# A change to a kernel

A Trainium2 kernel in Tile. Each change is traced through the code before it is run; then its result is given, and at the end why.

## The inputs

From the reference program:

~~~python
D_MODEL = 1024
BATCH = 1
SEQ = 256
DEPTH = 2
N_MIXERS = 4
F32 = jnp.float32
ROPE_THETA = 10000.0
DEEPNORM_ALPHA = (2.0 * DEPTH) ** 0.25
DEEPNORM_BETA = (8.0 * DEPTH) ** -0.25
LN_EPS = 1e-5
NEG_INF = -1e30
D_FF = ((8 * D_MODEL + 3 * 256 - 1) // (3 * 256)) * 256
RWKV_HEAD_DIM = 64
RWKV_HEADS = D_MODEL // RWKV_HEAD_DIM
RWKV_LORA_DECAY = 64
RWKV_LORA_ICLR = 64
RWKV_LORA_GATE = 128
RWKV_GN_EPS = 64e-5
GDN_HEAD_DIM = 128
GDN_HEADS = D_MODEL // GDN_HEAD_DIM
GDN_CONV = 4
GDN_CHUNK = 64
GDN_QKV = 3 * GDN_HEADS * GDN_HEAD_DIM
GDN_PROJ = 4 * GDN_HEADS * GDN_HEAD_DIM + 2 * GDN_HEADS
DIFF_HEADS = 8
DIFF_HEAD_DIM = D_MODEL // (2 * DIFF_HEADS)
ATTN_Q_BLOCK = 128
SWA_HEAD_DIM = 64
SWA_Q_HEADS = D_MODEL // SWA_HEAD_DIM
SWA_KV_HEADS = SWA_Q_HEADS // 8
SWA_WINDOW = 128
SWA_QKV = (SWA_Q_HEADS + 2 * SWA_KV_HEADS) * SWA_HEAD_DIM
N_META = 16
BLOCK = 128
SSD_HEADS = 8
SSD_HEAD_DIM = 64
SSD_D = SSD_HEADS * SSD_HEAD_DIM
SSD_GROUPS = 2
SSD_STATE = 64
def setup_inputs(seed=0):
    out = dict(first_inputs(seed))
    for name, value in second_inputs(seed + 1).items():
        if name != "x":
            out[name + "_2"] = value
    return out
def setup_inputs(seed=0):
    import zlib
    import numpy as np
    out = dict(_drawn_inputs(seed))
    spreads = {}
    factors = {'rwkv_w1': 8.0,
     'rwkv_w2': 8.0,
     'rwkv_a0': 5.752,
     'rwkv_k_k': 4.178,
     'rwkv_gn_g': 8.0,
     'rwkv_gn_b': 8.0,
     'gdn_norm_g': 8.0,
     'conv_b_2': 6.205,
     'd_skip_2': 8.0,
     'ssd_norm_g_2': 7.804,
     'fox_f_b_2': 27.984,
     'mla_q_norm_g_2': 8.0,
     'mla_kv_norm_g_2': 8.0}
    for name, (base, spread) in spreads.items():
        noise = np.random.default_rng([zlib.crc32(name.encode()), seed]).standard_normal(out[name].shape)
        drawn = base * np.exp(spread * noise) if base else spread * noise
        out[name] = jnp.asarray(drawn.astype(out[name].dtype))
    for name, factor in factors.items():
        out[name] = (out[name] * factor).astype(out[name].dtype)
    return out
~~~

## The kernel

This version passes the check below. Parts that the changes do not touch are left out, as marked.

~~~python
import math
from itertools import islice
from contextlib import ExitStack, contextmanager, nullcontext
import numpy as np
import concourse.bass as bass
import concourse.tile as tile
from concourse import mybir
from concourse.bass import ts
F32 = mybir.dt.float32
F32R = mybir.dt.float32r
AF = mybir.ActivationFunctionType
ALU = mybir.AluOpType
# ... lines 13 to 15 left out
NCH = 8
NFF = 22
# ... lines 18 to 20 left out
class Net:
# ... lines 22 to 67 left out
    def split(self, pool, name, src, T, tag=None):
        tag = tag or name
        h = pool.tile([128, T], F32R, name=name + "h", tag=tag + "h")
        l = pool.tile([128, T], F32R, name=name + "l", tag=tag + "l")
        self.split_to(h, l, src)
        return h, l
    def raw(self, name, g, n=1024, col=0):
        r = self.rawp.tile([128, n], F32, name="wr", padded_shape=[128, 1024])
        with self.tc.issue_after(self.first) if self.first is not None else nullcontext():
# ... lines 77 to 86 left out
    def wblock(self, name, g, kc=NCH):
        tiles = [self.weight(name, g * ((kc + 7) // 8) + i, min(8, kc - 8 * i) * 128) for i in range((kc + 7) // 8)]
        def f(k):
            h, l = tiles[k // 8]
            return h[:, ts(k % 8, 128)], l[:, ts(k % 8, 128)]
        return f
    def project(self, name, blocks, xs, T, per, cut=lambda g: 0):
        mm = self.nc.tensor.matmul
        nxt, late = self.wblock(name, blocks[0][0]), None
        for i, (g, done) in enumerate(blocks):
            w = nxt
            if i + 1 < len(blocks):
                nxt = self.wblock(name, blocks[i + 1][0])
            t0 = cut(g)
            o = self.ps("pj", T - t0)
            c = 0
            for k in range(NCH):
                wh, wl = w(k)
                for a, b in ((wh, xs[k][0]), (wh, xs[k][1]), (wl, xs[k][0])):
                    mm(o, a, b[:, t0:], start=(c == 0), stop=(c == 23))
                    c += 1
                    if c % per == 0 and c < 24:
                        if late:
                            late()
                            late = None
                        yield
            late = done(o)
            yield
        if late:
            late()
    def mm3(self, outs, ws, xs, kfirst=False, order=None):
        mm = self.nc.tensor.matmul
        K = len(xs)
        order = list(order if order is not None else range(K))
        if kfirst:
            for i, k in enumerate(order):
                for o, w in zip(outs, ws):
                    wh, wl = w(k)
                    mm(o, wh, xs[k][0], start=(i == 0), stop=False)
                    mm(o, wl, xs[k][0], start=False, stop=False)
            for o, w in zip(outs, ws):
                for i, k in enumerate(order):
                    mm(o, w(k)[0], xs[k][1], start=False, stop=(i == K - 1))
        else:
            for o, w in zip(outs, ws):
                for i, k in enumerate(order):
                    wh, wl = w(k)
                    mm(o, wh, xs[k][0], start=(i == 0), stop=False)
                    mm(o, wh, xs[k][1], start=False, stop=False)
                for i, k in enumerate(order):
                    mm(o, w(k)[1], xs[k][0], start=False, stop=(i == K - 1))
    def lnexp(self, after=None):
        with self.tc.issue_after(after.ins) if after is not None else nullcontext():
            self.nc.scalar.preload_act_table_set("natural_log_exp_and_others")
    def layer_norm(self, psums, xs, scale, eps, g, b, T, t_, split=None, front=None, slow=True, direct=0):
        nc, ap = self.nc, self.actp
        d = []
        mean = self.ps("S", T)
        msq = self.ps("S", T)
        q = [None] * NCH
        def squares(k):
            q[k] = t_("q")
            nc.scalar.activation(q[k], d[k], AF.Square)
            for i, (ps, a, t) in enumerate(((mean, sa, d), (msq, qa, q))):
                if i < direct:
                    nc.tensor.matmul(ps, self.ones1k, t[k], start=(k == 0), stop=(k == NCH - 1))
                elif 0 < k < NCH - 1:
                    nc.vector.tensor_tensor(a, t[0] if k == 1 else a, t[k], op=ADD)
        sa, qa, m0 = t_("sa"), t_("qa"), t_("m0")
        for k in range(NCH):
            ps = psums(k)
            if k == 1:
                m0p = self.ps("pt", T)
                nc.tensor.matmul(m0p, self.ones1k, d[0], start=True, stop=True)
                nc.scalar.activation(m0, m0p, AF.Copy, scale=8.0)
                nc.vector.tensor_tensor(d[0], d[0], m0, op=SUB)
                for i in range(1, NCH if slow else 1):
                    nc.vector.tensor_tensor(xs[i], xs[i], m0, op=SUB)
                squares(0)
            r = ap.tile([128, T], F32, name=f"r{k}", padded_shape=[128, T2])
            nc.vector.scalar_tensor_tensor(r, ps, scale(k) if callable(scale) else scale, xs[k], op0=MUL, op1=ADD)
            d.append(r)
            if k:
                if not slow:
                    nc.vector.tensor_tensor(r, r, m0, op=SUB)
                squares(k)
        for ps, a, b_ in ((mean, sa, d[-1]), (msq, qa, q[-1]))[direct:]:
            nc.tensor.matmul(ps, self.ones1k, a, start=True, stop=False)
            nc.tensor.matmul(ps, self.ones1k, b_, start=False, stop=True)
        for _ in range(self.keep):
            nc.tensor.matmul(self.ps("pt", T), self.ones1k, d[-1], start=True, stop=True)
        m2, v, R = t_("m2"), t_("v"), t_("y")
        nc.scalar.activation(m2, mean, AF.Square)
        nc.vector.scalar_tensor_tensor(v, msq, eps, m2, op0=ADD, op1=SUB)
        nc.scalar.activation(v, v, AF.Ln)
        nc.scalar.activation(R, v, AF.Exp, scale=-0.5)
        sub = lambda k: nc.vector.tensor_tensor(d[k], d[k], mean, op=SUB)
        for k in range(4):
            sub(k)
        xn, sp = [], []
        f = META if front is not None else 0
        gs, bs = split or (g, b)
        def parts(k):
            nc.vector.tensor_tensor(sp[k][1][:, f:], u[k], sp[k][0][:, f:].bitcast(F32), op=SUB)
            if f:
                nc.vector.tensor_tensor(sp[k][1][:, :f], front[:, k], sp[k][0][:, :f].bitcast(F32), op=SUB)
        u = []
        for k in range(NCH):
            nc.vector.tensor_tensor(d[k], d[k], R, op=MUL)
            if k < 4:
                sub(k + 4)
            xn.append(ap.tile([128, f + T], F32, name=f"x{k}", padded_shape=[128, T2]))
            if split is not None:
                sp.append([ap.tile([128, f + T], F32R, name=f"s{k}{q}", padded_shape=[128, T2]) for q in "hl"])
                if f:
                    nc.scalar.copy(sp[k][0][:, :f], front[:, k])
                nc.scalar.activation(sp[k][0][:, f:], d[k], AF.Identity, scale=gs(k), bias=bs(k))
                u.append(t_("u") if split else xn[k][:, f:])
                nc.scalar.activation(u[k], d[k], AF.Identity, scale=gs(k), bias=bs(k))
                if k > 1:
                    parts(k - 2)
            else:
                nc.scalar.activation(xn[k], d[k], AF.Identity, scale=g(k), bias=b(k))
            if f:
                nc.gpsimd.tensor_copy(xn[k][:, :f], front[:, k])
        if split is not None:
# ... lines 213 to 220 stand in the diff
        with (self.psum(pj=5, S=2, pt=1) if own_psum else nullcontext()), self.tc.tile_pool(name="hid", bufs=1) as hp, self.tc.tile_pool(name="ft", bufs=2) as fp:
            hs = []
            def evac(gp, up, j):
                sg = fp.tile([128, T], F32, name="sg")
                self.last = nc.scalar.activation(sg, gp, AF.Silu)
                hh = fp.tile([128, T], F32, name="hh")
                nc.vector.tensor_tensor(hh, sg, up, op=MUL)
                hs.append(self.split(hp, f"h{j}", hh, T))
            for j in range(0, NFF, 2):
                ws = [self.wblock(wi, 2 * j + q) for q in range(4)]
                outs = [self.ps("pj", T) for _ in range(4)]
                self.mm3(outs, ws, sp, kfirst=(j == 0))
# ... lines 233 to 243 stand in the diff
class Second:
    def __init__(self, net, cst):
        self.n = net
        nc, cp, I = net.nc, net.cp, net.I
        self.mask = cst.tile([128, 3, T2], F32, name="amask")
        nc.sync.dma_start(self.mask, I["amask"])
        self.rope = cst.tile([128, 2, T2], F32, name="rope")
        nc.sync.dma_start(self.rope, I["rope"])
        self.tri = cst.tile([128, 128], F32, name="tri")
        nc.sync.dma_start(self.tri, I["tri"])
        self.ones = cst.tile([128, T2], F32, name="onest")
        nc.vector.memset(self.ones, 1.0)
        self.o256 = cst.tile([128, 128], F32, name="o256")
        nc.vector.memset(self.o256, 1.0 / 256)
        self.o128 = cst.tile([128, 128], F32, name="o128")
        nc.vector.memset(self.o128, 1.0 / 128)
        self.nid = cst.tile([64, 64], F32, name="nid")
        nc.vector.tensor_scalar(self.nid, net.ident[0:64, 0:64], -1.0, None, op0=MUL)
        self.identR = cst.tile([128, 128], F32R, name="identR")
        nc.scalar.copy(self.identR, net.ident)
    def rsq(self, y, ms, eps):
        nc = self.n.nc
        nc.scalar.activation(y, ms, AF.Ln, bias=self.n.consts[eps])
        nc.scalar.activation(y, y, AF.Exp, scale=-0.5)
        return y
    def mixer(self, l, xs, sp, f0):
        n, nc, P = self.n, self.n.nc, self.n.P
        T, TQ = T2, T2 - f0
        tc = self.n.tc
        with ExitStack() as es:
            es.enter_context(n.psum(pj=2, pt=1, yp=1, bc=1, S=2, sy=1))
            kp = es.enter_context(tc.tile_pool(name="mk", bufs=1))
            tp = es.enter_context(tc.tile_pool(name="mt", bufs=2))
            win = f"w_in{l}"
            kt = lambda name, w=T, dt=F32: kp.tile([128, w], dt, name=name)
            tt_ = lambda name, w=T, bufs=1: tp.tile([128, w], F32, name=name, bufs=bufs)
            pj = lambda: n.ps("pj", T)
            mm = nc.tensor.matmul
            outs = [n.ps(t, T) for t in ("pj", "pj", "yp", "bc")]
            n.mm3(outs, [n.wblock(win, i) for i in range(4)], sp, kfirst=True)
            pa, pckv, pB, pC = outs
            cum = kt("cum")
            cumh = kp.tile([64, T], F32R, name="cumh")
            cuml = kp.tile([64, T], F32R, name="cuml")
            tokq = kp.tile([128, 3, 8], F32, name="tokq")
            toks = kp.tile([128, 3, 72], F32, name="toks")
            K = kp.tile([128, 4, T], F32, name="mlaK")
            Q = kp.tile([128, 4, T], F32, name="mlaQ")
            def gates():
                mcol = kp.tile([64, 1], F32, name="mcol")
                nc.scalar.activation(mcol, P(f"alog{l}")[0:64], AF.Exp)
                nc.vector.tensor_scalar(mcol, mcol, -1.0, None, op0=MUL)
                z = tt_("spz")[0:64]
                nc.vector.tensor_scalar(z, pa[0:64], P(f"fab{l}")[0:64], P("sgn")[0:64], op0=ADD, op1=MUL)
                kr1 = tt_("kr1", bufs=2)
                kr2 = tt_("kr2", bufs=2)
                nc.vector.tensor_tensor(kr1[64:96], pa[64:96], self.rope[64:96, 0], op=MUL)
                nc.vector.tensor_tensor(kr2[64:96], pa[96:128], self.rope[96:128, 0], op=MUL)
                e = tt_("spe")[0:64]
                nc.scalar.activation(e, z, AF.Abs)
                nc.scalar.activation(e, e, AF.Exp, scale=-1.0)
                lw = tt_("kr1", bufs=2)[0:64]
                nc.scalar.activation(lw, e, AF.Ln, bias=1.0)
                nc.vector.tensor_tensor(K[64:96, 0], kr1[64:96], kr2[64:96], op=ADD)
                for h in range(1, 4):
                    nc.scalar.copy(K[64:96, h], K[64:96, 0])
                yield
                w1 = tt_("kr2", bufs=2)[0:64]
# ... lines 312 to 323 left out
                for i, (t0, tn) in enumerate(FQT[1:]):
# ... lines 325 to 328 left out
                for i, (t0, tn) in enumerate(STT):
# ... lines 330 to 339 left out
            def rms_in(chunks, ones, g, name, tags, out, w=T):
# ... lines 341 to 350 left out
                for i, q in enumerate(sq):
# ... lines 352 to 354 left out
                for i, r in enumerate(raws):
                    nc.vector.scalar_tensor_tensor(r, r, g(i), y, op0=MUL, op1=MUL)
                    out.append(n.split(kp, f"{name}{i}", r, w, tag=tags[i]))
# ... lines 358 to 381 left out
            def take_v(c):
                def done(o):
# ... lines 384 to 386 left out
                    for i, (t0, tn) in enumerate(FQT):
# ... lines 388 to 394 left out
            def heads():
# ... lines 396 to 403 left out
                for i, (t0, tn) in enumerate(FQT):
# ... lines 405 to 427 left out
            def states():
# ... lines 429 to 434 left out
                for g in range(2):
                    row = []
                    r = slice(64 * g, 64 * g + 64)
                    for i, (s0, sn) in enumerate(STT):
                        ps = n.ps("sy", T - s0)
                        mm(ps[:sn], Bn[r, s0:s0 + sn], Cn[r, s0:T], start=True, stop=True)
                        c = kp.tile([128, T - s0], F32, name=f"cb{g}_{i}")
# ... lines 442 to 449 left out
            def attend(c, q, k, v, fox):
# ... lines 451 to 453 left out
                def score(hh, i):
# ... lines 455 to 460 left out
                    S = n.ps("S", T)
# ... lines 462 to 479 left out
                    nc.scalar.activation(t[:qn, :kn], t[:qn, :kn], AF.Exp, scale=-1.0, bias=mn[:qn, 0:1], accum_out=mn[:qn, 1:2])
# ... lines 481 to 509 left out
                for u in range(len(units) + 2):
# ... lines 511 to 516 left out
                    if u == len(units) + 1:
                        key = (4 if fox else 6) + c
                        ys[key] = n.split(kp, f"yo{key}", yp[:, f0:], TQ)
# ... lines 520 to 536 left out
            def ssd():
                for i, (s0, sn) in enumerate(STT):
# ... lines 539 to 554 left out
                for c in range(4):
                    yp = n.ps("sy", T)
                    ysum[c] = kt(f"ys{c}")[:, :TQ]
                    for hh in range(2):
                        h = 2 * c + hh
                        bc = bcast(h)
                        for i, (s0, sn) in enumerate(STT):
# ... lines 562 to 579 left out
            def norms(gidx):
# ... lines 581 to 588 left out
                for e_ in range(2):
                    c = 2 * gidx + e_
                    nc.vector.scalar_tensor_tensor(ysum[c], ysum[c], P(f"ssdg{l}", c), y, op0=MUL, op1=MUL)
                    ys[c] = n.split(kp, f"yo{c}", ysum[c], TQ)
            def chain(*gens):
                for g in gens:
                    yield from g
            def when(ready, gen):
                while not ready():
                    yield
                yield from gen()
            have = set()
            def marked(i, done):
                def f(o):
                    done(o)
                    have.add(i)
                return f
            blocks = [(4, pcq.append), (5, pcq.append)] + [(12 + c, take_x(c)) for c in range(4)] + fox_blocks[0] + fox_blocks[1] + [(16 + c, take_z(c)) for c in range(4)]
            blocks = [(g, marked(g, done)) for g, done in blocks]
            run_spread((gates(), 6, 0, 0.142), (latents(), 7, 0, 0.15), (states(), 10, 0.088, 0.409), (when(lambda: len(cqn) > 1, heads), 9, 0.15, 0.3),
                       (n.project(win, blocks, sp, T, 8, lambda g: f0 if g in (4, 5, 6, 7) or g > 15 else 0), 384 // 8, 0, 1),
                       (chain(when(lambda: "q" in have, lambda: mla(0)), mla(1), when(lambda: 10 in have, lambda: fox(0)), when(lambda: 11 in have, lambda: fox(1))), 24 if f0 else 28, 0.307, 0.874),
                       (when(lambda: 15 in have and "s" in have, ssd), 33, 0.565, 0.919))
            order = [6, 7, 4, 0, 1, 5, 2, 3]
            xin = [ys[k] for k in range(8)]
            got, ahead = {}, []
            def out(k):
                if k not in got:
                    m = 4 if k == 0 else 2
                    outs = [n.ps(t, TQ) for t in ("pj", "pj", "yp", "bc")[:m]]
                    ws = ahead.pop() if ahead else [n.wblock(f"w_out{l}", k + i) for i in range(m)]
                    for a, b in ((0, 5), (5, 8)) if k == 0 else ((0, 8),):
                        for o, w in zip(outs, ws):
                            for i in range(a, b):
                                wh, wl = w(order[i])
                                h, lo = xin[order[i]]
                                mm(o, wh, h, start=(i == 0), stop=False)
                                mm(o, wh, lo, start=False, stop=False)
                                mm(o, wl, h, start=False, stop=(i == 7))
                    if k + m < NCH:
                        ahead.append([n.wblock(f"w_out{l}", k + m + i) for i in range(2)])
                    got.update({k + i: o for i, o in enumerate(outs)})
                return got[k]
            return n.layer_norm(out, [x[:, f0:] for x in xs], ISQ2, 0.5e-5, lambda k: P(f"ln2_g{l}", k), lambda k: P(f"ln2_b{l}", k), TQ,
                                lambda nm: tp.tile([128, TQ], F32, padded_shape=[128, T], name=nm, tag={"m0": "spz", "sa": "kr1", "qa": "kr2", "q": "rq", "m2": "spe", "v": "ckb", "y": "ckb"}[nm],
                                                   bufs=2 if nm not in ("m0", "m2") else 1), (), slow=False)
    def layer(self, l, xs, sp, last):
        n, P = self.n, self.n.P
        T = T2
        xs, sp = n.ffn(f"ffn1_in{l}", f"ffn1_out{l}", xs, sp, 0.5 * ISQ2, 0.5e-5,
                       lambda k: P(f"ln1_g{l}", k), lambda k: P(f"ln1_b{l}", k), T)
        f0 = META if last else 0
        xs, sp = self.mixer(l, xs, sp, f0)
        return n.ffn(f"ffn2_in{l}", f"ffn2_out{l}", xs, sp, 0.5 * ISQ2, 0.5e-5,
                     lambda k: P(f"ln3_g{l}", k), lambda k: P(f"ln3_b{l}", k), T - f0, None if last else ())
def run_together(*gens):
    live = [[g, n, 0] for g, n in gens if g is not None]
    while live:
        e = min(live, key=lambda e: (e[2] + 1) / e[1])
        try:
            next(e[0])
            e[2] += 1
        except StopIteration:
            live.remove(e)
def run_spread(*gens):
    live = [[g, n, a, b, 0] for g, n, a, b in gens]
    while live:
        e = min(live, key=lambda e: e[2] + (e[3] - e[2]) * (e[4] + 1) / e[1])
        try:
            next(e[0])
            e[4] += 1
        except StopIteration:
# ... lines 661 to 667 stand in the diff
    def mod_tile(self, l, part):
        m = self.mod[l, part] = self.modp.tile([128, 8], F32, name=f"mod{l}_{part}", bufs=1)
        return m
    def mod_out(self, l, part, g, pm):
        nc, m, c = self.n.nc, self.mod[l, part], slice(4 * g, 4 * g + 4)
        b = self.n.P(f"ada_b{l}", part * 8, 8)
        if part in (0, 3):
            nc.vector.tensor_tensor(m[:, c], pm, b[:, c], op=ADD)
        else:
            nc.vector.scalar_tensor_tensor(m[:, c], pm, 1.0, b[:, c], op0=ADD, op1=ADD)
            if part in (2, 5):
                nc.vector.tensor_scalar(m[:, c], m[:, c], ISQ2, None, op0=MUL)
    def adas(self, todo, pool, after=None, ring=None):
        n, nc = self.n, self.n.nc
        def out(l, part, g, acc):
            pm = n.ps("pt", 4)
            for j in range(4):
                nc.tensor.matmul(pm[:, j:j + 1], acc[:, ts(j, 128)], self.onecol, start=True, stop=True)
            self.mod_out(l, part, g, pm)
        held = None
        if callable(after):
            after = after()
        for l, part in todo:
            self.mod_tile(l, part)
            for g in range(2):
                acc = pool.tile([128, 512], F32, name="adacc", bufs=2)
                for q in range(4):
                    r = (ring or self.adap).tile([128, 1024], F32, name="adar")
                    with n.tc.issue_after(after) if after is not None else nullcontext():
                        nc.sync.dma_start(r, n.I[f"ada{l}"][part * 8 + g * 4 + q])
                    after = None
                    for k in range(2):
                        c = self.cond[:, 2 * q + k:2 * q + k + 1]
                        if q == k == 0:
                            nc.vector.tensor_scalar(acc, r[:, ts(k, 512)], c, None, op0=MUL)
                        else:
                            nc.vector.scalar_tensor_tensor(acc, r[:, ts(k, 512)], c, acc, op0=MUL, op1=ADD)
                    if q == 1 and held:
                        out(*held)
                    yield
                held = l, part, g, acc
        yield
        out(*held)
    def ada_start(self, pool, xs):
        n, nc = self.n, self.n.nc
        zero = pool.tile([128, 128], F32, name="zero0")
        nc.vector.memset(zero, 0.0)
        for part in range(2):
            self.mod_tile(0, part)
        loads = []
        for g in range(2):
            for part in range(2):
                for q in range(4):
                    r = pool.tile([128, 1024], F32, name=f"ada{g}{part}{q}")
                    self.last_load = nc.sync.dma_start(r, n.I["ada0"][part * 8 + g * 4 + q]).ins
                    loads.append(r)
            for k in range(4 * g, 4 * g + 4):
                with n.tc.issue_after(self.last_load):
                    self.last_load = nc.sync.dma_start(xs[k], n.I["x"][k]).ins
        held = None
        for g in range(2):
            for part in range(2):
                pm = n.ps("S" if part else "C", 4)
                nc.tensor.matmul(pm, zero, zero[:, 0:4], start=True, stop=False)
                acc = pool.tile([128, 512], F32, name="adacc0", bufs=2)
# ... lines 733 to 757 left out
    def affine(self, l, j):
        n, nc, P = self.n, self.n.nc, self.n.P
        m, q = (l, 3) if j == 0 else (l + 1, 0)
        sh, sc = self.mod[m, q], self.mod[m, q + 1]
        gs = self.modp.tile([128, 8], F32, name="ags", bufs=2)
        bs = self.modp.tile([128, 8], F32, name="abs", bufs=2)
        nc.vector.tensor_tensor(gs, sc, P(f"ln_g{l}{j}", 0, 8), op=MUL)
        nc.vector.tensor_tensor(bs, sc, P(f"ln_b{l}{j}", 0, 8), op=MUL)
        nc.vector.tensor_tensor(bs, bs, sh, op=ADD)
        return lambda k: gs[:, k:k + 1], lambda k: bs[:, k:k + 1]
    def ln(self, psums, xs, l, j, t_):
        n, P = self.n, self.n.P
        ga = self.mod[l, 2 + 3 * j]
        return n.layer_norm(psums, xs, lambda k: ga[:, k:k + 1], 0.5e-5, lambda k: P(f"ln_g{l}{j}", k),
                            lambda k: P(f"ln_b{l}{j}", k), T1, t_, self.affine(l, j), slow=False, direct=1)
# ... lines 773 to 814 left out
    def rwkv(self):
        n, nc, P, T = self.n, self.n.nc, self.n.P, T1
        tc = n.tc
        with ExitStack() as es:
# ... lines 819 to 827 left out
            def new_x(tag="x{}"):
                return [n.actp.tile([128, T], F32, name=f"x{k}", tag=tag.format(k), padded_shape=[128, T2]) for k in range(NCH)]
            st = [dict() for _ in range(NCH)]
# ... lines 831 to 833 left out
            with tc.tile_pool(name="adl", bufs=1) as adl:
                self.ada_start(adl, xs)
            tp = es.enter_context(tc.tile_pool(name="rt", bufs=1, reuse_waits="tile"))
# ... lines 837 to 841 left out
            def shifted(k):
                u = n.actp.tile([128, T + 1], F32, name=f"r{k}", padded_shape=[128, T2])
                nc.gpsimd.memset(u[:, 0:1], 0.0)
                nc.scalar.activation(u[:, 1:], xs[k], AF.Identity, scale=sc[:, k:k + 1], bias=sh[:, k:k + 1])
# ... lines 846 to 859 left out
            def lerps(i, name, out):
                if name == "M":
                    M = kp.tile([128, 2, NCH, T], F32R, name="Mset", tag="M")
                for k in range(NCH):
# ... lines 864 to 872 left out
            def lora(i, bank):
# ... lines 874 to 878 left out
                for k in range(NCH):
                    for a, b, m in ((0, 64, 3), (64, 128, 4)) if i == 0 else ((0, 128, 5),):
                        c = slice(128 * k + a, 128 * k + b)
                        nc.scalar.activation(mw[:, c], w[:, c], AF.Copy, scale=P("mu", m * 8 + k))
                for k in range(NCH):
# ... lines 884 to 893 left out
            def sigmoid(t, ps, nbias=0.0):
                nc.scalar.activation(t, ps, AF.Exp, scale=-1.0, bias=nbias)
                nc.vector.tensor_scalar(t, t, 1.0e18, 1.0, op0=MIN, op1=ADD)
                nc.scalar.activation(t, t, AF.Ln)
                nc.scalar.activation(t, t, AF.Exp, scale=-1.0)
# ... lines 899 to 902 left out
            yo = [None] * NCH
            KP = self.KAPPA
            H = [slice(0, 64), slice(64, 128)]
            def project(c, names="krv"):
                for nm in names:
# ... lines 908 to 910 left out
                    for k in range(NCH):
                        wh, wl = w(k)
                        with tc.issue_after(self.anchor) if self.anchor is not None and k % 2 < 0 else nullcontext():
                            for i, (a, b) in enumerate(((wh, L[k][0]), (wh, L[k][1]), (wl, L[k][0]))):
# ... lines 915 to 920 left out
            def stage_a(c):
# ... lines 922 to 926 left out
                for i, nm in enumerate(("SW", "AI")):
# ... lines 928 to 936 left out
                nc.scalar.activation(q, d["k"], AF.Square, scale=P("k_k", c))
# ... lines 938 to 940 left out
                nc.scalar.activation(rn, ps, AF.Ln, scale=64.0, bias=n.consts[1e-6])
                nc.scalar.activation(rn, rn, AF.Exp, scale=-0.5)
# ... lines 943 to 953 left out
                nc.scalar.activation(f, f, AF.Exp, scale=-KP)
# ... lines 955 to 960 left out
                nc.scalar.activation(E2, ds_, AF.Exp, scale=KP)
                nc.scalar.activation(E1, ds_, AF.Exp, scale=-KP)
                nc.scalar.activation(E0, dp, AF.Exp, scale=-KP)
# ... lines 964 to 1042 left out
            def stage_c(c):
                d = st[c]
                yp = n.ps("S", T)
                S = None
                for j in range(4):
                    cj = ts(j, 64)
                    if S is None:
# ... lines 1050 to 1056 left out
                    for r in H:
                        nc.tensor.matmul(yp[r, cj], d["vt"][r, cj], d["Rk"][r, cj], start=True, stop=False)
                        if S is not None:
                            nc.tensor.matmul(yp[r, cj], S[r], d["AR"][r, j, 1], start=False, stop=False)
                        anchor = nc.tensor.matmul(yp[r, cj], sa[r], d["Rb"][r, cj], start=False, stop=True).ins
                    if j < 3:
# ... lines 1063 to 1068 left out
                        if S is None:
# ... lines 1070 to 1074 left out
                        S = S2
# ... lines 1076 to 1085 left out
                nc.scalar.activation(q, ps, AF.Ln, bias=n.consts[64e-5])
                nc.scalar.activation(q, q, AF.Exp, scale=-0.5)
# ... lines 1088 to 1098 left out
            for g, m in ((gk, 4), (gr, 4)):
                for _ in range(m):
                    next(g)
# ... lines 1102 to 1105 left out
            for _ in range(1):
                next(first)
# ... lines 1108 to 1111 left out
            more = self.adas(self.PARTS[0], tp)
# ... lines 1113 to 1121 left out
            def tail():
                for _ in more:
                    yield
                have.add("more")
# ... lines 1126 to 1130 left out
            run_spread((tail(), 8 * len(self.PARTS[0]) + 1, om, om + lm),
                       *((after(lambda p=p: project(p), ("f", p), ("f", p - 1)), 24, p - 1 + of, p - 1 + of + lf) for p in range(1, NCH)),
                       *((after((lambda p=p: stage_a(p)) if p else (lambda: first), ("a", p), ("f", p)), 12, p + oa, p + oa + la) for p in range(NCH)),
                       *((after(lambda p=p: stage_b(p), ("b", p), ("a", p)), 12, p + ob, p + ob + lb) for p in range(NCH)),
                       *((after(lambda p=p: stage_c(p), ("c", p), ("b", p)), 6, p + oc, p + oc + lc) for p in range(NCH)),
                       (after(early, "e", "more", ("a", 7), ("c", 5)), 56, oe, oe + le))
            xs = new_x("s{}h")
            for k in range(NCH):
# ... lines 1139 to 1142 left out
    def ahead(self, wname, yo, banks, rest, zero):
        n, nc, T = self.n, self.n.nc, T1
        w, o = [], []
        def chunk(g, k):
# ... lines 1147 to 1149 left out
            for i, (a, b) in enumerate(((wh, yh), (wl, yh), (wh, yl))):
                nc.tensor.matmul(o[g], a, b, start=False, stop=(k == 7 and g % 2 == 1 and i == 2))
        def early():
            z = zero()
            nc.scalar.copy(z, n.zcol.to_broadcast([128, 512]))
            for g in range(NCH):
# ... lines 1156 to 1161 left out
                for k in range(6):
                    while yo[k] is None:
# ... lines 1164 to 1169 left out
            while yo[6] is None:
                yield
            for g in range(NCH):
# ... lines 1173 to 1236 left out
    def gdn(self, xs, sp):
        n, nc, P, T = self.n, self.n.nc, self.n.P, T1
        tc = n.tc
        with ExitStack() as es:
            es.enter_context(n.psum(pj=2, pt=1, G=1, C=1, B=2, S=1))
            kp = es.enter_context(tc.tile_pool(name="gk", bufs=1))
            tp = es.enter_context(tc.tile_pool(name="gt", bufs=1))
# ... lines 1244 to 1268 left out
            nc.scalar.activation(bg[0:32], ps[0:32], AF.Tanh, scale=0.5)
# ... lines 1270 to 1277 left out
            nc.scalar.activation(e[R], e[R], AF.Exp, scale=-1.0)
            nc.scalar.activation(lw[R], e[R], AF.Ln, bias=1.0)
# ... lines 1280 to 1295 left out
            st = [dict() for _ in range(4)]
# ... lines 1297 to 1311 left out
            def take_z(h):
                def done(o):
# ... lines 1314 to 1316 left out
                    last = nc.scalar.activation(zs[h], o, AF.Tanh, scale=0.5)
# ... lines 1318 to 1324 left out
            def stage_a(p):
# ... lines 1326 to 1354 left out
                for i in range(2):
# ... lines 1356 to 1366 left out
                    nc.scalar.activation(gl0[:, 1:2], gcol(0, h), AF.Exp, scale=-1.0, bias=gl0[:, 0:1])
# ... lines 1368 to 1373 left out
                    for J in range(2):
                        u = 2 * i + J
                        for a, dst in enumerate((N, PT)):
# ... lines 1377 to 1385 left out
                    nc.scalar.activation(kt[:, 0:128], ps[:, 0:128], AF.Copy, scale=gl0[:, 2:3])
                    nc.scalar.activation(kt[:, 128:256], ps[:, 128:256], AF.Copy, scale=egc[:, h:h + 1])
                    for J in range(2):
                        nc.scalar.activation(vt[:, ts(J, 128)], ps[:, ts(2 + J, 128)], AF.Copy, scale=q3[:, i, 2, J:J + 1])
# ... lines 1390 to 1392 left out
            def conv(ps, j, dst):
# ... lines 1394 to 1397 left out
                nc.scalar.activation(a, ps, AF.Copy, scale=cw[:, j * 4 + 3:j * 4 + 4])
# ... lines 1399 to 1408 left out
                X = d["X"] = XTF[p % 2]
                yield from self.inverse2(d["N"], 4, m1T, eye, mlo, X, tp)
                for i in range(2):
                    ps = n.ps("B", 384)
                    for J in range(2):
                        nc.tensor.matmul(ps[:, ts(J, 128)], X[:, 2 * i + J], d[f"vt{i}"][:, ts(J, 128)], start=True, stop=True)
                    nc.tensor.matmul(ps[:, 256:384], d[f"kt{i}"][:, 128:256], X[:, 2 * i + 1], start=True, stop=True)
                    o = d[f"U{i}"] = t_(f"U{i}", 2, 384)
                    nc.scalar.copy(o, ps)
                    if i:
                        have.add(("b", p))
                    yield
            def stage_c(p):
                while ("b", p) not in have:
                    yield
                d = st[p]
                for i in range(2):
                    h = 2 * p + i
                    U = d[f"U{i}"]
                    ps = n.ps("C", 128)
                    nc.tensor.matmul(ps, d[f"kt{i}"][:, 0:128], U[:, 0:128], start=True, stop=True)
                    S = t_(f"st{i}", 1, 128)
                    nc.scalar.copy(S, ps)
                    yield
                    ps = n.ps("C", 128)
                    nc.tensor.matmul(ps, U[:, 256:384], S, start=True, stop=True)
                    W1 = t_(f"w1{i}", 1, 128)
                    nc.vector.tensor_tensor(W1, U[:, 128:256], ps, op=SUB)
                    yield
                    po = n.ps("S", 384)
                    nc.tensor.matmul(po[:, 0:128], d["PT"][:, 2 * i], U[:, 0:128], start=True, stop=True)
                    nc.tensor.matmul(po[:, 128:256], d["KQ"][i][:, 1, 1], S, start=True, stop=True)
                    nc.tensor.matmul(po[:, 256:384], d["PT"][:, 2 * i + 1], W1, start=True, stop=True)
                    o = t_(f"o{i}")
                    rq = d["rq"]
                    nc.scalar.activation(o[:, 0:128], po[:, 0:128], AF.Copy, scale=rq[:, 2 * i:2 * i + 1])
                    t = t_(f"ot{i}", 1, 128)
                    nc.scalar.activation(t, po[:, 128:256], AF.Copy, scale=egc[:, h:h + 1])
                    nc.vector.tensor_tensor(t, t, po[:, 256:384], op=ADD)
                    nc.vector.tensor_scalar(o[:, 128:256], t, rq[:, 2 * i + 1:2 * i + 2], None, op0=MUL)
                    yield
                    ss = t_(f"oss{i}", 1, 4)
                    q = t_(f"oq{i}")
                    for J in range(2):
                        nc.scalar.activation(q[:, ts(J, 128)], o[:, ts(J, 128)], AF.Square, accum_out=ss[:, J:J + 1])
                    nc.vector.tensor_scalar(ss[:, 0:2], ss[:, 0:2], 1.0 / 128, 1e-6, op0=MUL, op1=ADD)
                    nc.gpsimd.tensor_tensor(ss[:, 2:4], ss[:, 0:2], pw[:, 2:4], op=ALU.pow)
                    for J in range(2):
                        nc.vector.tensor_scalar(o[:, ts(J, 128)], o[:, ts(J, 128)], ss[:, 2 + J:3 + J], None, op0=MUL)
                    yield
                    while h not in have:
                        yield
                    ps = n.ps("S", T)
                    for J in range(2):
                        nc.tensor.transpose(ps[:, ts(J, 128)], o[:, ts(J, 128)], n.ident)
                    nc.vector.scalar_tensor_tensor(zs[h], ps, P("gng"), zs[h], op0=MUL, op1=MUL)
                    yo[h] = n.split(kp, f"yo{h}", zs[h], T)
                    if i:
                        have.add(("c", p))
                    yield
            blocks = [((8, 0, 16)[a] + 2 * p + i, take(p, a, i)) for p in range(4) for a in range(3) for i in range(2)]
            late = [(24 + h, take_z(h)) for h in range(8)]
            for e, at in enumerate([16, 18, 20, 22, 28, 29, 30, 31]):
                blocks.insert(at, late[e])
            per = 6
# ... lines 1474 to 1481 stand in the diff
                while any(q not in have for q in keys):
                    yield
                yield from g()
            g0, g1, g2 = 0.167, 0.205, 0.1
            la, lb, lc = 0.054, 0.228, 0.172
            run_spread((n.project("gin", blocks, sp, T, per), 768 // per, 0, 1),
                       *((stage_a(p), 10, g0 + g1 * p, g0 + g1 * p + la) for p in range(4)),
                       *((stage_b(p), 15, g0 + g1 * p + la, g0 + g1 * p + la + lb) for p in range(4)),
                       *((stage_c(p), 10, g0 + g1 * p + la + lb, g0 + g1 * p + la + lb + lc) for p in range(4)),
                       (tail(), 8 * len(self.PARTS[2]) + 1, 0.062, 0.806),
                       (when(early, ("c", 2), "more"), 56, 1.114, 1.315))
            n_ps = n.ps
            n.ps = lambda tag, T=512: n_ps({"S": "B", "pt": "C"}.get(tag, tag), T)
            return self.ln(out, xs, 1, 0, lambda nm: tp.tile([128, T], F32, name=nm, tag={"m0": "o0", "sa": "o1", "qa": "oq0", "q": "za", "m2": "oq1", "v": "D0", "y": "D1", "u": "cva"}[nm], bufs=2 if nm in "qu" else 1))
    def ffn(self, l, xs, sp, front=None):
        n, nc, P = self.n, self.n.nc, self.n.P
        ga = lambda k: self.mod[l, 5][:, k:k + 1]
        with ExitStack() as es:
            es.enter_context(n.psum(pj=5, S=2, pt=1))
# ... lines 1501 to 1511 stand in the diff
                         lambda k: P(f"ln_g{l}1", k), lambda k: P(f"ln_b{l}1", k), T1,
                         (lambda _: self.affine(l, 1)) if front is None else (), hook=hook, own_psum=False, front=front)
def network(tc, I, out, cols):
    nc = tc.nc
    with ExitStack() as ctx:
        net = Net(ctx, tc, I, cols, T2)
        xs = []
        with tc.tile_pool(name="modp", bufs=1) as modp, tc.tile_pool(name="adap", bufs=2) as adap:
            front = modp.tile([128, NCH, META], F32, name="front")
            first = First(net)
            first.start(modp, adap)
            xs, sp = first.rwkv()
            nc.sync.dma_start(front, I["meta"])
            xs, sp = first.ffn(0, xs, sp)
            xs, sp = first.gdn(xs, sp)
            xs, sp = first.ffn(1, xs, sp, front)
        with tc.tile_pool(name="cst", bufs=1, reuse_waits="tile") as cst:
            second = Second(net, cst)
            for l in range(2):
                xs, sp = second.layer(l, xs, sp, l == 1)
            for k in range(NCH):
                nc.sync.dma_start(out[k], xs[k])
class Packer:
    def __init__(self):
        self.cols, self.parts, self.n = {}, [], 0
    def add(self, name, a):
        a = np.asarray(a)
        assert a.shape[0] == 128 and a.ndim == 2, (name, a.shape)
        self.cols[name] = self.n
        self.parts.append(a)
        self.n += a.shape[1]
    def vec(self, name, v):
        v = np.asarray(v).reshape(-1, 128)
        self.add(name, v.T)
def pack_w(W, groups, kc):
    W = np.asarray(W)
    Wz = np.concatenate([W, np.zeros((W.shape[0], 1), W.dtype)], 1)
    out = []
    for g in groups:
        g = np.asarray(g)
        g = np.where(g < 0, W.shape[1], g)
        b = Wz[:, g].reshape(kc, 128, len(g)).transpose(1, 0, 2)
        out.append(b.reshape(128, kc * len(g)))
    return np.ascontiguousarray(np.stack(out))
def pack_nat(W):
    W = np.asarray(W)
    kc, nb = W.shape[0] // 128, W.shape[1] // 128
    b = W.reshape(kc, 128, nb, 128).transpose(2, 1, 0, 3)
    b = np.ascontiguousarray(b).reshape(nb, 128, kc * 128)
    if kc <= 8:
        return b
    pieces = -(-kc // 8)
    b = np.concatenate([b, np.zeros((nb, 128, (pieces * 8 - kc) * 128), b.dtype)], 2)
    return np.ascontiguousarray(b.reshape(nb, 128, pieces, 1024).transpose(0, 2, 1, 3)).reshape(nb * pieces, 128, 1024)
def pack_ffn(gate, up, down):
    g, u = pack_nat(gate), pack_nat(up)
    return np.ascontiguousarray(np.stack([g, u], 1)).reshape(2 * NFF, 128, 1024), pack_nat(down)
def rng_(a, n):
    return list(range(a, a + n))
def pack_second(A, pk, inp):
    g = lambda name: np.asarray(inp[name + "_2"])
    zero = lambda n: [-1] * n
    Z, XBC, DT, FQ, FK, FV, FF, CQ, CKV, KR = 0, 512, 1280, 1288, 1544, 1800, 2056, 2060, 2316, 2444
    blkA = rng_(DT, 8) + zero(24) + rng_(FF, 4) + zero(28) + rng_(KR, 32) + rng_(KR + 16, 16) + rng_(KR, 16)
    order = sum([rng_(a, n) for a, n in ((CKV, 128), (XBC + 512, 256), (CQ, 256), (FQ, 256), (FK, 256), (FV, 256), (XBC, 512), (Z, 512))], blkA)
    groups = [order[128 * i:128 * i + 128] for i in range(20)]
    uq = sum([rng_(96 * h, 96) + rng_(96 * h + 80, 16) + rng_(96 * h + 64, 16) for h in range(4)], [])
    ukv = sum([rng_(128 * h, 64) for h in range(4)], []) + sum([rng_(128 * h + 64, 64) for h in range(4)], [])
    for l in range(2):
        for f in ("ffn1", "ffn2"):
# ... lines 1582 to 1604 left out
    for i, (q0, qn) in enumerate(FQT):
# ... lines 1606 to 1613 left out
    for i, s in enumerate((1.0, -(96.0 ** -0.5))):
# ... lines 1615 to 1617 left out
def pack_first(A, pk, inp):
# ... lines 1619 to 1632 left out
    for i, nm in enumerate(("rr", "rk", "rv")):
# ... lines 1634 to 1667 left out
def kernel(**inputs):
# ... lines 1669 to 1676 left out
    A["x"] = np.asarray(inputs["x"])[0].T.reshape(NCH, 128, T1)
    A["meta"] = np.asarray(inputs["meta_2"]).T.reshape(NCH, 128, META).transpose(1, 0, 2)
# ... lines 1679 to 1684 left out
    out = nc.dram_tensor("out_0_dram", (NCH, 128, T1), F32, kind="ExternalOutput").ap()
# ... lines 1686 to 1690 left out
~~~

## The check

Each version is built for the chip and then run in the instruction-level simulator with its race detector on. The run must end, and the outputs must be finite and agree with the reference within bounds. A version can fail by a data race, a semaphore race, a deadlock, NaN or inf, wrong values, a read of memory that it has not written, or a refusal by the build. The simulator fills memory that was never written with NaN and refuses most reads of bytes that still belong to an earlier tile. Tile gives a tile its slot at its first write; tiles of one tag take their slots in the order in which the code first writes them, while other ready work may be reordered; a deadlock over slots is found when the kernel is built.

## Change 1, to the kernel above

~~~diff
--- before.py
+++ after.py
@@ -213,8 +213,12 @@
             for k in range(NCH - 2, NCH):
                 parts(k)
         if split:
-            for k in range(NCH):
-                nc.scalar.activation(xn[k], d[k], AF.Identity, scale=g(k), bias=b(k))
+            def residual():
+                for k in range(NCH):
+                    nc.scalar.activation(xn[k], d[k], AF.Identity, scale=g(k), bias=b(k))
+                    if k % 2:
+                        yield
+            self.residual = residual()
         return xn, sp
     def ffn(self, wi, wo, xs, sp, scale, eps, g, b, T, split=(), hook=None, own_psum=True, front=None):
         nc = self.nc
@@ -233,11 +237,13 @@
                 for q in range(2):
                     evac(outs[2 * q], outs[2 * q + 1], j + q)
                 if hook:
-                    hook(j)
+                    hook(0, j // 2)
             self.lnexp(self.last)
             def down(n):
                 o = self.ps("pj", T)
                 self.mm3([o], [self.wblock(wo, n, NFF)], hs)
+                if hook:
+                    hook(1, n)
                 return o
             return self.layer_norm(down, xs, scale, eps, g, b, T, lambda nm: fp.tile([128, T], F32, name=nm, bufs=2 if nm in "qu" else 1),
                                    split(hp) if callable(split) else split, front)
@@ -661,7 +667,8 @@
             live.remove(e)
 class First:
     KAPPA = math.exp(-0.5)
-    PARTS = [[(0, 2), (0, 3), (0, 4)], [(0, 5), (1, 0), (1, 1), (1, 2), (1, 3)], [(1, 4)], [(1, 5)]]
+    PARTS = [[(0, 2), (0, 3), (0, 4)], [(0, 5), (1, 0), (1, 1), (1, 2)], [(1, 3), (1, 4)], [(1, 5)]]
+    HOOKS = [[0, 0, 2, 2, 3, 3, 3, 3, 3, 3, 3], [2, 1, 1, 1, 1, 1, 1]], [[0, 0, 1, 1, 1, 1, 1, 1, 1, 1, 1], [0, 0]]
     def __init__(self, net):
         self.n = net
         self.anchor = None
@@ -1474,8 +1481,11 @@
             early, out = self.ahead("gd_out", yo, ("G", "pt", "pj", "pj"), lambda g, q: n.actp.tile([128, T], F32R, name=f"s{g}{q}", padded_shape=[128, T2]),
                                     lambda: tp.tile([128, 512], F32R, name="zero", tag="kq0", bufs=2))
             more = self.adas(self.PARTS[2], tp, lambda: n.last_raw)
+            residual = n.residual
             def tail():
-                for _ in more:
+                for i, _ in enumerate(more):
+                    if i > 1:
+                        next(residual, None)
                     yield
                 have.add("more")
             def when(g, *keys):
@@ -1501,11 +1511,14 @@
             accp = es.enter_context(n.tc.tile_pool(name="adp", bufs=1))
             ring = es.enter_context(n.tc.tile_pool(name="adap2", bufs=4))
             more = self.adas(self.PARTS[1 + 2 * l], accp, lambda: n.last_raw, ring)
-            per = -(-(8 * len(self.PARTS[1 + 2 * l]) + 1) // 9)
-            def hook(j):
-                for _ in range(0 if j < 4 else per):
+            residual = n.residual
+            def hook(down, j):
+                steps = self.HOOKS[l][down]
+                if not down and j > 1:
+                    next(residual, None)
+                for _ in range(steps[j] if j < len(steps) else 0):
                     next(more, None)
-                if j == NFF - 2:
+                if j == len(steps) - 1 and down:
                     for _ in more:
                         pass
             return n.ffn(f"ffn_in{l}", f"ffn_out{l}", xs, sp, ga, 0.5e-5,
~~~

### Trace

1. The hunks in order.
 - `layer_norm`: the loop that wrote `xn[k]` (tags `x{k}` in `actp`) from `d[k]` (tags `r{k}`) becomes a generator stored in `self.residual`, with a yield after each odd k.
 - `Net.ffn`: `hook(j)` becomes `hook(0, j // 2)`, and a new `hook(1, n)` is called inside `down(n)`. Matmuls into PSUM tag `pt` and DMAs into `adar` can now fall in the down phase.
 - `PARTS`/`HOOKS`: part (1, 3) moves from list 1 to list 2, and per-call step tables are added. The `mod1_3` tile moves.
 - `gdn`: `tail` advances `residual` when `i > 1`.
 - `First.ffn`: the hook advances `residual` for up-phase calls with j > 1, advances `more` by the table, and drains it at the last table entry of the down phase.

2. Is `residual` finished before `xs` is read? It yields after k = 1, 3, 5 and 7, so four `next` calls emit all eight writes. In `First.ffn` the up phase calls `hook(0, 0..10)`, and calls 2 to 10 give nine `next` calls. All `xn` are written by call 5. The first read of `xs` there is `scalar_tensor_tensor(r, ps, ..., xs[k], ...)` in `layer_norm`, after `down(0)`. Closed for both ffn calls.

3. For `gdn`, list 2 now has two parts. `adas` yields 8 times per part plus one bare `yield`, so 17. `tail` calls `next(residual, None)` for i = 2..16, fifteen times. `run_spread` runs until every generator ends, and `self.ln(out, xs, ...)` comes after it. Closed on the printed lines.

4. Do the deferred reads of `d[k]` survive? `d` comes from `ap.tile(... name=f"r{k}")` in `actp`, not from the closing `t_` pools, and the next printed writer of tag `r{k}` is the following `layer_norm`, after the residual has run. `g(k)` and `b(k)` are `P("ln_g..")` parameters. The final `First.ffn` passes `split=()`, so `if split:` is false and no generator replaces the old one. Lines 1139 to 1142 and the `actp` buffer count are left out; nothing printed conflicts.

5. Counts of `more` in ffn(1): PARTS[3] has one part, so 9 yields. HOOKS[1][0] sums to 9, and HOOKS[1][1] has length 2, so `hook(1, 1)` drains it. The final `out(*held)` runs there. The only consumer is `ga`, that is `mod[1, 5]`, used as `scale(k)`. From k = 0 on columns 0:4 are read, after `hook(1, 0)`. The g = 0 `out` was emitted at the sixth `next`. Columns 4:8 are first read at k = 4, after the drain at n = 1. Closed.

6. Counts of `more` in ffn(0): PARTS[1] has four parts, so 32 + 1 = 33 yields. HOOKS[0][0] sums as 0+0+2+2+7·3 = 25. HOOKS[0][1] sums to 8, total 33, and `hook(1, 6)` drains the rest. Every part is therefore emitted by the time `down(6)` returns. Whether each is emitted before its reader is a separate question.

7. Generator by hand, ffn(0):
 - next 1: (0,5) g0 q0. next 4: g0 q3.
 - next 5: `held` = (0,5) g0, then g1 q0. next 6: q1, `out` of (0,5) g0.
 - next 9: (1,0) g0 q0. next 10: `out` of (0,5) g1.
 - next 17: (1,1) g0 q0. next 18: `out` of (1,0) g1, so `mod[1,0]` is complete.
 - next 21: (1,1) g1 q0. next 22: `out` of (1,1) g0, writing `mod[1,1][:, 0:4]`.
 - next 24: (1,1) g1 q3.
 - next 25: `held` = (1,1) g1, `mod_tile(1,2)`, (1,2) g0 q0, yield.
 - next 26: `if q == 1 and held: out(*held)`, which writes `mod[1,1][:, 4:8]`.
 The up phase stops at next 25.

8. Who reads `mod[1,1]`, and when? `First.ffn(0)` passes `(lambda _: self.affine(l, 1))` as `split`. `Net.ffn` evaluates `split(hp) if callable(split) else split` as an argument of `self.layer_norm(down, ...)`. Arguments are evaluated before the body, hence before any `psums(k)` and any `hook(1, n)`. With l = 0, j = 1, `affine` takes `m, q = (l + 1, 0)`, so `sh` = `mod[1,0]` and `sc` = `mod[1,1]`, and emits `tensor_tensor(gs, sc, P(...), op=MUL)` and `tensor_tensor(bs, sc, ...)` over all eight columns.

9. Could the missing write still come first? The emission of `out` for (1,1) g1 sits in next 26, which is the first step of `hook(1, 0)` (two steps), after `down(0)`. The read precedes it in the code, so Tile records the write as following the read and cannot turn it into a producer. No other printed line advances `more`: its body starts at the first `next`. Before the change nine calls gave `per` = ceil(41/9) = 5 steps each, 45 against 41 yields, and `j == NFF - 2` drained the rest, so `affine` saw everything. The new table is one step short.

10. What do columns 4:8 hold? `mod1_1` is its own named tile in `modp` with `bufs=1`, opened at the start of `network` and open through all of the first half. Its only writers are the two `mod_out` calls, `m[:, c]` with c = 0:4 and 4:8. On the printed lines its bytes have no earlier owner in that pool, though the placement before it is not printed. Never-written bytes are filled with NaN, so `gs[:, 4:8]` and `bs[:, 4:8]` become NaN on the VectorE multiply. The Activation with `scale=gs(k), bias=bs(k)` for k = 4..7 then makes `sp[4..7]` NaN, and gdn's projections spread it to every output.

11. Remaining places. `pt` has one bank in ffn: each `pm` is read at once by `mod_out`, so the order of first writes has no cycle. `ga` for ffn(0) needs `mod[0,5]`, complete at next 10. `mod[1,2]` is emitted by the drain in `down(6)`, before gdn. `mod[1,3]` and `mod[1,4]` are complete when `tail` ends, before `affine(1, 0)` is evaluated in `self.ln`. All close.

12. Weighing: the deferred residual is sound on the printed lines. The one fault is certain on every schedule: `affine(0, 1)` reads `mod[1,1][:, 4:8]` one generator step before it is written. The cause is an unwritten read (G). Since the simulator fills such bytes with NaN rather than refusing them, the expected first symptom is NaN at `gs`, with G as the close alternative.

Verdict before the run: it produces NaN or inf (chance of passing: 4 in 100).

### Result

The version read memory that it had not written, or went out of bounds.

~~~text
RuntimeError: Attempt to read data for sbuf tensor mod1_1_6278 (id: 1098) accessed memory that's partially uninitialized
~~~

## Trying a fix

Steps 7 to 9 of the trace found this: `mod1_1` in the message is the tile whose columns 4:8 `affine` reads after only 25 up-phase steps. Step 26 must move before `down`; taking it from the first down entry keeps the total at 33.

~~~diff
--- before.py
+++ after.py
@@ -669,5 +669,5 @@
     KAPPA = math.exp(-0.5)
     PARTS = [[(0, 2), (0, 3), (0, 4)], [(0, 5), (1, 0), (1, 1), (1, 2)], [(1, 3), (1, 4)], [(1, 5)]]
-    HOOKS = [[0, 0, 2, 2, 3, 3, 3, 3, 3, 3, 3], [2, 1, 1, 1, 1, 1, 1]], [[0, 0, 1, 1, 1, 1, 1, 1, 1, 1, 1], [0, 0]]
+    HOOKS = [[0, 0, 2, 3, 3, 3, 3, 3, 3, 3, 3], [1, 1, 1, 1, 1, 1, 1]], [[0, 0, 1, 1, 1, 1, 1, 1, 1, 1, 1], [0, 0]]
     def __init__(self, net):
         self.n = net
~~~

The up phase now makes 2 + 8 * 3 = 26 steps, so `out` for (1, 1), g = 1 is emitted before `affine(0, 1)` is evaluated. The down phase adds 7, and the drain stays at `hook(1, 6)`. No tile size or pool changes. The remaining risk is a second fault hidden behind the first, in the deferred residual or in left-out users of the `x` and `r` tags; the printed lines show none. Chance of passing: 90 in 100.

The patched version passed the check.

The pass confirms that the one-step shift lets the write precede `affine(0, 1)`; the patched version was not run on a chip. It cures the fault: the write now stands before the read, and the load and the multiplies of the same generator step move forward with it. One generator step goes back from the down phase to the up phase; the rest of the change stays. Because `layer_norm` first uses `gs` and `bs` after its `psums` loop, `affine` could instead be evaluated there.

## Why change 1 failed

The deciding rule comes from the code, where call arguments are evaluated before the callee's body runs, and from the message, by which such a read is refused. Before the change the up phase offered 45 steps for 41 yields and drained at `j == NFF - 2`, which protected this read.

A chip would be harmed too (not run): the read stands before its write in the code, so half of the scale and shift columns would come from whatever those bytes held.

The trace in hindsight. The cause was right, but the first symptom forecast was not: the run stopped at the read itself. Steps 7 and 8 decided it, and both hold.

Step 12 is false where it says "the simulator fills such bytes with NaN rather than refusing them": the message shows a refusal. Step 10 fails with it: "become NaN on the VectorE multiply" was not reached.

The other counts recompute: 33 yields in `ffn(0)`, 25 + 8 steps, 41 yields before the change, 17 in `gdn`.

Step 4 rested partly on left-out lines and the `actp` buffer count; the pass of the patched version settles that for the simulator. No second fault showed.

To carry over. When a generator's steps are spread over more hooks, count the step that emits each write and compare it with the point where each consumer is evaluated, including helpers evaluated as call arguments before the hooks inside the callee run.
